# A change to a kernel

A Trainium2 kernel in raw Bass. Each change is traced through the code before it is run; then its result is given, and at the end why.

## The inputs

From the reference program:

~~~python
D_MODEL = 1024
BATCH = 1
SEQ = 256
DEPTH = 1
HEAD_DIM = 64
N_MOBA_HEADS = 6
N_DIFF_HEADS = 6
N_SB_HEADS = 6
DIFF_QK_DIM = HEAD_DIM // 2
MOBA_BLOCK = 256
MOBA_TOPK = 3
MOBA_Q_CHUNK = 64
Q_BLOCK = 128
D_FF = 2816
N_BRANCH = 3
LN_EPS = 1e-5
SUBLN_EPS = 1e-5
MOBA_W = N_MOBA_HEADS * HEAD_DIM
DIFF_QK_W = N_DIFF_HEADS * 2 * DIFF_QK_DIM
DIFF_V_W = N_DIFF_HEADS * HEAD_DIM
SB_W = N_SB_HEADS * HEAD_DIM
IN_SIZES = (MOBA_W, MOBA_W, MOBA_W, DIFF_QK_W, DIFF_QK_W, DIFF_V_W, SB_W, SB_W, SB_W, N_BRANCH * D_MODEL)
N_IN = 3 * MOBA_W + 2 * DIFF_QK_W + DIFF_V_W + 3 * SB_W + N_BRANCH * D_MODEL
F32 = jnp.float32
DEPTH_2 = 2
N_A_LAYERS = DEPTH_2 // 2
N_B_LAYERS = DEPTH_2 - N_A_LAYERS
CONV_WIDTH = 3
N_HEADS = 16
HEAD_DIM_2 = D_MODEL // N_HEADS
N_KV_GROUPS = 4
HEADS_PER_GROUP = N_HEADS // N_KV_GROUPS
CMP_BLOCK = 32
CMP_STRIDE = 16
CMP_HIDDEN = 4 * HEAD_DIM_2
SEL_BLOCK = 64
N_SELECT = 16
WINDOW = 512
N_KV_SLOTS = 6
QUERY_CHUNK = 32
EPS = 1e-6
def setup_inputs(seed=0):
    out = dict(first_inputs(seed))
    for name, value in second_inputs(seed + 1).items():
        if name != "x":
            out[name + "_2"] = value
    return out
def setup_inputs(seed=0):
    import zlib
    import numpy as np
    out = dict(_drawn_inputs(seed))
    spreads = {}
    factors = {'b_gate': 8.0,
     'diff_lambda': 3.325,
     'diff_subln_g': 8.0,
     'ffn_norm_2': 3.505,
     'kv_norm_2': 8.0,
     'cmp_pos_2': 2.876,
     'cmp_b1_2': 41.066,
     'k_norm_2': 8.0,
     'q_norm_2': 8.0}
    for name, (base, spread) in spreads.items():
        noise = np.random.default_rng([zlib.crc32(name.encode()), seed]).standard_normal(out[name].shape)
        drawn = base * np.exp(spread * noise) if base else spread * noise
        out[name] = __import__('jax').numpy.asarray(drawn.astype(out[name].dtype))
    for name, factor in factors.items():
        out[name] = (out[name] * factor).astype(out[name].dtype)
    return out
~~~

## The kernel

This version passes the check below. Parts that the changes do not touch are left out, as marked.

~~~python
from contextlib import ExitStack
import concourse.bass as bass
from concourse import mybir
F32 = mybir.dt.float32
F32R = mybir.dt.float32r
BF16 = mybir.dt.bfloat16
ALU = mybir.AluOpType
ACT = mybir.ActivationFunctionType
AX = mybir.AxisListType
P = 128
D = 1024
KC = D // P
S = 256
NT = S // P
# ... lines 15 to 17 left out
SLOTS = 6
# ... lines 19 to 22 left out
BW = 384
BC = BW // P
BRANCH_HEADS = BW // HD
# ... lines 26 to 33 left out
GROUPS = 4
# ... lines 35 to 46 left out
def two_block_kernel(nc, t, out):
# ... lines 48 to 51 left out
    with ExitStack() as ctx:
# ... lines 53 to 84 left out
        X_PLACES = [(0, 0, bank[4]), (1, 0, bank[5]), (0, 1, bank[6]), (1, 1, bank[7])]
        MERGED_FIRST = [(0, 0, bank[6]), (1, 0, bank[7]), (0, 1, bank[0]), (1, 1, bank[1])]
        qk, v_mix, _, oT_hi, oT_lo, gates, b_gate, prob, probT, far, tmp, o_norm = layer_memory([
# ... lines 88 to 97 left out
        o_of = [o_norm[:, 1, :], gain[:, 2, S:2 * S]]
# ... lines 99 to 130 left out
        _, hT_hi, hT_lo, silu, h = layer_memory([
# ... lines 132 to 134 left out
        conv_v, conv_a, conv_c, conv_y, _, yT_hi, yT_lo, conv_b = layer_memory([
# ... lines 136 to 143 left out
        loaded_x = [[sem(f"loaded_x{i}_{half}") for half in range(2)] for i in range(NT)]
# ... lines 145 to 174 left out
        o_normed = sem("o_normed")
# ... lines 176 to 179 left out
        merged = sem("merged")
# ... lines 181 to 219 left out
        cmp_masked = sem("cmp_masked")
# ... lines 221 to 245 left out
        attended = sem("attended")
# ... lines 247 to 285 left out
        def has_ln(n):
            return n in ln_row
        def has_rms(n):
            return n in rms_of and n < last
# ... lines 290 to 300 left out
        rows_before = [NT * sum(has_rms(m) and phases[m] != KV for m in range(n)) for n in range(len(phases) + 1)]
        def normed_before(n):
            return NT * (ln_uses[n] + rms_uses[n])
        def normed_at(n, tt, which=None):
            kinds = [k for k, there in ((LN, has_ln(n)), (RMS, has_rms(n))) if there]
# ... lines 306 to 308 left out
        HEADS = BRANCH_HEADS
        MOBA, DIFF, STICK = range(3)
        QKV = {"q, k of moba": ([(0, 256), (256, 256)], 4, 0), "k of moba, q of diff": ([(512, 256), (1152, 256)], 4, 4),
# ... lines 312 to 315 left out
        TILES = [("v of moba, sb",), ("v of diff",), ("q, k of moba",), ("k of moba, q of diff",), ("q, k of diff",),
                 ("gate", MOBA, 0), ("gate", MOBA, 1), ("q, k of sb",), ("branch", MOBA, 0), ("branch", MOBA, 1),
                 ("k, v of sb",), ("gate", DIFF, 0), ("gate", DIFF, 1), ("branch", DIFF, 0), ("branch", DIFF, 1),
                 ("gate", STICK, 0), ("gate", STICK, 1), ("branch", STICK, 0), ("branch", STICK, 1)]
        MIX_SLABS = [(i, kh) for i, what in enumerate(TILES[:16]) for kh in range(1 if what[0] == "branch" else 2)]
        MIX_SLABS += [(16, 0), (17, 0), (16, 1), (18, 0)]
        STEPS = [8] + [1] * 8 + [2] + [1] * 6 + [2, 1, 1] + [4]
        MIX_LEAD = 5
        ROUND = [range(sum(STEPS[:i]), sum(STEPS[:i + 1])) for i in range(len(STEPS))]
        assert ROUND[-1].stop == len(MIX_SLABS) and len(STEPS) == 3 * HEADS + 2
        DIFF_GATED = 14
        MOBA_GATED = MIX_SLABS.index((TILES.index(("gate", MOBA, 1)), 1))
        def low_of(u, behind):
            at = ROUND[u][-1 if behind else 0] + MIX_LEAD
            return at - 1 if (u, behind) in ((9, True), (14, False)) or 10 <= u < 14 else at
        def ended_at(u):
# ... lines 332 to 339 stand in the diff
            return [bank[2 * (tile % 2)], bank[2 * (tile % 2) + 1]]
        def pair_reads(tile):
            return 2 * (tile // 2)
        def ends(d):
            tile, kh = MIX_SLABS[d]
            return tile if kh == 1 or TILES[tile][0] == "branch" else None
        def branch_slab(b, half):
            return MIX_SLABS.index((TILES.index(("branch", b, half)), 0))
        def before(u):
            return u if u // HEADS == DIFF or u == 2 * HEADS else u - 1
# ... lines 350 to 358 left out
        UNITS = 2 * GROUPS
        Q_IN = [[0, 1], [6, 7]]
        Q_T = [[1, 2], [6, 7]]
        SCORES = [[3, 4, 5], [0, 1, 2]]
# ... lines 363 to 388 left out
        def _(sp):
            def load(k, pieces):
# ... lines 391 to 393 left out
                for dst, src in pieces(slot):
                    sp.dma_start(dst, src).then_inc(arrived[slot], 32 // len(pieces(slot)))
            def columns(w, kh, spans, width=512):
                def pieces(slot):
                    dst = raw[:, slot, 0:4 * width].rearrange("p (k n) -> p k n", k=4)
# ... lines 399 to 421 left out
            def opening_part(kh, chunks, done):
                dst = raw[:, kh, :].rearrange("p (k n) -> p k n", k=4)
                for at, w in ((0, ffn_weights(0)[0]), (256, ffn_weights(0)[1])):
                    sp.dma_start(dst[:, chunks, at:at + 256], half_rows(w, kh)[:, chunks, 0:256]).then_inc(done, 16)
# ... lines 426 to 433 left out
            for n, kind in enumerate(phases):
                s0 = first_slab[n]
                if kind == FFN:
                    gate, up, down = ffn_weights(ffn_number[n])
                    def gate_up(j, kh):
                        def pieces(slot):
                            dst = raw[:, slot, :].rearrange("p (k n) -> p k n", k=4)
# ... lines 441 to 463 left out
                elif kind == MIXER:
                    w = t["w_in"][0]
                    for d, (tile, kh) in enumerate(MIX_SLABS):
                        what = TILES[tile]
# ... lines 468 to 474 left out
                        elif what[0] == "branch":
                            wb = t[("w_br_moba", "w_br_diff", "w_br_sb")[what[1]]][0]
                            src = wb[:, what[2] * 512:(what[2] + 1) * 512].rearrange("(k p) n -> p k n", p=P)
                            def pieces(slot):
                                dst = raw[:, slot, 0:BC * 512].rearrange("p (k n) -> p k n", k=BC)
# ... lines 480 to 497 left out
                elif kind == KV:
# ... lines 499 to 502 left out
                    for kv in range(2):
                        for part in range(2):
                            src = t["cmp_w1_2"][kv, part * 1024:(part + 1) * 1024, :].rearrange("(k p) n -> p k n", p=P)
                            def pieces(slot):
                                dst = raw[:, slot, :].rearrange("p (k n) -> p k n", k=8)
# ... lines 508 to 530 left out
        def _(pool):
# ... lines 532 to 598 left out
        def _(act):
            def split(k):
                if k >= TOTAL:
                    return
                slot, width = k % SLOTS, width_of(k)
                act.wait_ge(arrived[slot], 32 * (k // SLOTS + 1))
                nc.scalar.activation(w_hi[:, slot, 0:width], raw[:, slot, 0:width], ACT.Copy).then_inc(high_ready, 1)
            highs = [0]
            def split_to(k):
                while highs[0] <= k:
                    split(highs[0])
                    highs[0] += 1
# ... lines 611 to 657 left out
            for n, kind in enumerate(phases):
                s0 = first_slab[n]
                if kind == MIXER:
                    def tile_out(tile):
                        what = TILES[tile]
                        if what[0] in QKV:
                            _, blocks, first = QKV[what[0]]
                            act.wait_ge(slab_used, s0 + MIX_SLABS.index((tile, 1)) + 1)
                            if what[0] == "k, v of sb":
                                nc.scalar.activation(v_mix[:, :, 2 * BW:2 * BW + 256], pair_of(tile)[1][:].rearrange("p (t n) -> p t n", t=NT),
                                                     ACT.Copy).then_inc(pair_read[tile % 2], 1)
                            for i in range(blocks // 2):
                                at, src = first + 2 * i, pair_of(tile)[i][:].rearrange("p (k m) -> p k m", k=2)
                                queries = min(2, max(0, 4 * BC + BC - at)) if at >= 4 * BC else 0
# ... lines 672 to 676 left out
                    def sigmoids(tile):
                        what = TILES[tile]
                        if what[0] == "gate" and what[2] == 1:
# ... lines 680 to 686 stand in the diff
                            act.wait_ge(gate_sum, 4 * b + 2 * half + tt + 1)
                            nc.scalar.activation(g, g, ACT.Sigmoid).then_inc(gated, 1)
                    def logs_of(u):
                        p, z, k = prob[:, u % 2, :], bank[4 + u % 2][:, 0:BW], 3 * (u - 2 * HEADS)
# ... lines 691 to 697 left out
                    def weights_of(u):
                        b = u // HEADS
# ... lines 700 to 719 left out
                    def pair_out(p, src):
                        b = p // BC
                        if b > 0:
                            act.wait_ge(slab_used, s0 + branch_slab(b - 1, 1) + 1)
                        nc.scalar.activation(oT_hi[:, p % BC, :], src, ACT.Copy).then_inc(oT_high, 1)
                    def pair_begins(p):
# ... lines 726 to 731 left out
                        nc.scalar.activation(o_of[p % 2], bank[7][:, 0:S], ACT.Copy).then_inc(o_copied, 1)
                        act.wait_ge(o_copied, k + 1)
                        nc.scalar.activation(ms_of[p % 2], o_of[p % 2], ACT.Square).then_inc(o_square, 1)
                    def pair_roots(p):
                        k = p - BC
                        act.wait_ge(o_spread, k + 1)
                        if k > 0:
                            act.wait_ge(o_normed, k)
                        nc.scalar.activation(o_root, ms_of[p % 2], ACT.Ln).then_inc(o_log, 1)
                        act.wait_ge(o_log, k + 1)
                        nc.scalar.activation(o_root, o_root, ACT.Exp, scale=-0.5).then_inc(o_rstd, 1)
                    def tiles(i, leave):
                        for d in ROUND[i]:
                            if ends(d) is not None:
                                leave(ends(d))
                    split_to(s0 + 2 + MIX_LEAD)
                    tile_out(TILES.index(("q, k of moba",)))
                    split_to(s0 + 4 + MIX_LEAD)
                    nc.scalar.preload_act_table_set("natural_log_exp_and_others")
                    weights_of(0)
                    split_to(s0 + 5 + MIX_LEAD)
                    tile_out(TILES.index(("k of moba, q of diff",)))
                    split_to(s0 + 7 + MIX_LEAD)
                    for u in range(3 * HEADS):
                        ended, behind = ended_at(u), normed_pair(u)
                        early = behind is not None and u >= 2 * HEADS
                        if early:
                            act.wait_ge(o_normed, behind - BC + 1)
                            pair_out(behind, o_of[behind % 2])
                        tiles(u + 1, tile_out)
                        transposed(u)
                        if u + 1 == 2 * HEADS:
                            logs_of(u + 1)
                            logs_of(u + 2)
                        if ended is not None and ended // BC == DIFF:
# ... lines 767 to 785 stand in the diff
                            split_to(s0 + ROUND[u + 1][-1] + MIX_LEAD)
                    pair_begins(3 * BC - 1)
                    gate_half(STICK, 0)
                    split_to(s0 + 34)
                    evacuate_input(inputs_before(n) + 1, MERGED_FIRST[0:2])
                    gate_half(STICK, 1)
# ... lines 792 to 860 left out
                if kind == NSA:
# ... lines 862 to 888 left out
                    def transposed_weights(w):
                        act.wait_ge(selT_psum, w + 1)
                        if w >= 2:
                            act.wait_ge(sel_out, w - 1)
                        for b in range(2):
                            ins = nc.scalar.activation(sel_pT[:, w % 2, b, :], bank[SCORES[w % 2][b]][:], ACT.Copy)
                        ins.then_inc(selT_act, 1)
# ... lines 896 to 898 left out
                    transposed_weights(0)
                    exponentials(1)
                    transposed_weights(1)
# ... lines 902 to 912 stand in the diff
                            split_to(s0 + 7)
                        transposed_weights(w)
                    evacuate_input(inputs_before(n) + 1, HALVES_FIRST)
# ... lines 916 to 964 left out
        def _(dve):
# ... lines 966 to 970 left out
            def split(k):
                if k >= TOTAL:
                    return
                slot, width = k % SLOTS, width_of(k)
                dve.wait_ge(high_ready, k + 1)
                nc.vector.tensor_tensor(w_lo[:, slot, 0:width], raw[:, slot, 0:width],
                                        w_hi[:, slot, 0:width].bitcast(F32), ALU.subtract).then_inc(low_ready, 1)
            lows = [0]
            def split_to(k):
                while lows[0] <= k:
                    split(lows[0])
                    lows[0] += 1
# ... lines 983 to 1085 left out
            for n, kind in enumerate(phases):
                s0 = first_slab[n]
                if kind == MIXER:
                    def tile_out(tile):
                        what, src = TILES[tile], pair_of(tile)
# ... lines 1091 to 1097 left out
                        elif what[0] == "gate":
                            _, b, half = what
# ... lines 1100 to 1102 left out
                            if b > 0:
                                dve.wait_ge(merged, 4 * b)
# ... lines 1105 to 1108 left out
                        elif what[0] == "branch":
                            _, b, half = what
                            at = slice(half * 512, (half + 1) * 512)
                            dve.wait_ge(slab_used, s0 + branch_slab(b, half) + 1)
                            for tt in range(NT):
                                dve.wait_ge(gated, 4 * b + 2 * half + tt + 1)
                                y = z_sb[:, tt, at]
                                if b == MOBA:
                                    nc.vector.tensor_tensor(y, gates[:, tt, at], src[tt][:], ALU.mult).then_inc(merged, 1)
                                else:
                                    dve.wait_ge(merged, 4 * b)
                                    step(nc.vector.tensor_tensor(gates[:, tt, at], gates[:, tt, at], src[tt][:], ALU.mult))
                                    nc.vector.tensor_tensor(y, y, gates[:, tt, at], ALU.add).then_inc(merged, 1)
                            dve.wait_ge(merged, 4 * b + 2 * half + 2)
                            nc.vector.engine_nop().then_inc(pair_read[tile % 2], 2)
                    def maxima_of(u):
                        b, hd = u // HEADS, u % HEADS
# ... lines 1126 to 1144 left out
                    def weights_of(u):
                        b = u // HEADS
                        if b == STICK:
                            p, z = prob[:, u % 2, :], bank[4 + u % 2][:, 0:BW]
                            dve.wait_ge(logs, 3 * (u - 2 * HEADS) + 3)
# ... lines 1150 to 1173 left out
                    def pair_spread(p):
                        dve.wait_ge(o_sums, p - BC + 1)
                        nc.vector.tensor_scalar(ms_of[p % 2], bank[7][:, S:2 * S], 1.0 / HD, SUBLN_EPS, ALU.mult, ALU.add).then_inc(o_spread, 1)
                    def pair_norm(p):
                        o = o_of[p % 2]
                        dve.wait_ge(o_rstd, p - BC + 1)
                        step(nc.vector.tensor_tensor(near_one, o_root, o_root, ALU.mult))
                        step(nc.vector.scalar_tensor_tensor(out=near_one, in0=near_one, scalar=-0.5, in1=ms_of[p % 2], op0=ALU.mult, op1=ALU.mult))
                        step(nc.vector.scalar_tensor_tensor(out=near_one, in0=near_one, scalar=1.5, in1=o_root, op0=ALU.add, op1=ALU.mult))
                        nc.vector.scalar_tensor_tensor(out=o, in0=o, scalar=out_gain, in1=near_one,
                                                       op0=ALU.mult, op1=ALU.mult).then_inc(o_normed, 1)
                    def pair_out(p, src):
                        dve.wait_ge(oT_high, p + 1)
                        nc.vector.tensor_tensor(oT_lo[:, p % BC, :], src, oT_hi[:, p % BC, :].bitcast(F32), ALU.subtract)\
                            .then_inc(oT_ready, 1)
                    diff_branch = TILES.index(("branch", DIFF, 0))
                    def tiles(i):
# ... lines 1191 to 1203 left out
                    for u in range(3 * HEADS):
                        ended, behind = ended_at(u), normed_pair(u)
                        early = behind is not None and u >= 2 * HEADS
                        if early:
                            pair_norm(behind)
                            pair_out(behind, o_of[behind % 2])
                        tiles(u + 1)
                        if summed_at(u) is not None:
                            pair_spread(summed_at(u))
                        if 0 < u < 2 * HEADS - 1:
                            maxima_of(u + 1)
                        if u + 1 == 2 * HEADS:
                            weights_of(u + 1)
                            weights_of(u + 2)
                        if behind is not None and not early:
                            pair_norm(behind)
                        if u > 0 and (behind is None or early) and MOBA_GATED not in ROUND[u]:
                            split_to(s0 + low_of(u, False))
                        if u + 1 < 2 * HEADS:
                            weights_of(u + 1)
                        if behind is not None and not early:
                            pair_out(behind, o_of[behind % 2])
                        if u == DIFF_GATED:
                            split_to(s0 + low_of(u, True))
# ... lines 1228 to 1233 stand in the diff
                            split_to(s0 + low_of(u, True))
                    pair_out(3 * BC - 1, bank[7][:, 0:S])
                    split_to(s0 + 33)
                    tile_out(TILES.index(("branch", STICK, 0)))
                    split_to(s0 + 34)
                    tile_out(TILES.index(("gate", STICK, 1)))
                    evacuate_input(inputs_before(n) + 1, MERGED_FIRST[0:2])
                    tile_out(TILES.index(("branch", STICK, 1)))
# ... lines 1242 to 1347 left out
                if kind == NSA:
# ... lines 1349 to 1382 left out
                    def row_maxima(w):
                        dve.wait_ge(sel_scored, w + 1)
                        if w >= 2:
                            dve.wait_ge(sel_exped, w - 1)
                        for b in range(3):
                            heads = 4 if b == 0 else 2
                            to = sel_max[:, w % 2, 0:4] if b == 0 else sel_max[:, w % 2, 2 + 2 * b:4 + 2 * b]
                            ins = nc.vector.tensor_reduce(to, bank[SCORES[w % 2][b]][:].rearrange("p (r m) -> p r m", r=heads), AX.X, ALU.max)
                        step(ins)
                        nc.vector.tensor_scalar(sel_max[:, w % 2, :], sel_max[:, w % 2, :], -1.0, None, ALU.mult).then_inc(sel_neg, 1)
                    def transposed_weights(w):
                        dve.wait_ge(selT_psum, w + 1)
                        if w >= 2:
                            dve.wait_ge(sel_out, w - 1)
                        nc.vector.tensor_copy(sel_pT[:, w % 2, 2, :], bank[SCORES[w % 2][2]][:]).then_inc(selT_dve, 1)
                    def weigh(w):
                        pair, rest, branch = w // 4, (w // 2) % 2, 1 + w % 2
                        dve.wait_ge(sel_exped, w + 1)
                        dve.wait_ge(branch_gates, 1)
                        step(nc.vector.reciprocal(sel_sum[:, w % 2, :, :], sel_sum[:, w % 2, :, :]))
                        gate = branch_gate[:].rearrange("p t (q g e r c) -> p t q g e r c", q=2, g=2, e=2, c=3)[:, :, pair, :, rest, :, branch]
                        nc.vector.tensor_tensor(sel_coef[:, w % 2, :, :].rearrange("p t (g r) -> p t g r", g=2),
                                                sel_sum[:, w % 2, :, :].rearrange("p t (g r) -> p t g r", g=2), gate, ALU.mult).then_inc(sel_weighed, 1)
                    def add_unit(w):
                        dve.wait_ge(sel_weighed, w + 1)
                        dve.wait_ge(sel_out, w + 1)
                        z_w = unit_columns(z_sb[:], w)
                        if w == 0:
                            for tt in range(NT):
                                for i in (0, 2):
                                    at = slice(tt * PER_GROUP + i, tt * PER_GROUP + i + 2)
                                    each = sel_coef[:, 0, tt, i:i + 2].unsqueeze(2).to_broadcast([P, 2, HD])
                                    ins = nc.vector.tensor_tensor(z_w[:, tt, i // 2, :].rearrange("p (r d) -> p r d", d=HD),
                                                                  bank[6][:].rearrange("p (r d) -> p r d", d=HD)[:, at, :], each, ALU.mult)
                            ins.then_inc(attended, 1)
                            dve.wait_ge(attended, 1)
                            return
                        each = sel_coef[:, w % 2, :, :].rearrange("p t r -> p (t r)").unsqueeze(2).to_broadcast([P, NT * PER_GROUP, HD])
                        step(nc.vector.tensor_tensor(sel_add[:].rearrange("p (r d) -> p r d", d=HD),
                                                     bank[6 + w % 2][:].rearrange("p (r d) -> p r d", d=HD), each, ALU.mult))
                        nc.vector.tensor_tensor(z_w, z_w, sel_add[:].rearrange("p (t g n) -> p t g n", t=NT, g=2), ALU.add).then_inc(attended, 1)
                        dve.wait_ge(attended, w + 1)
# ... lines 1425 to 1436 left out
                    row_maxima(1)
                    transposed_weights(0)
                    weigh(0)
                    top, total = cmp_row[:, 0, :, :], cmp_row[:, 1, :, :]
                    def masked(j):
# ... lines 1442 to 1448 left out
                        ins.then_inc(cmp_masked, 1)
                    dve.wait_ge(cmp_masks, 1)
                    masked(0)
                    row_maxima(2)
                    transposed_weights(1)
                    masked(1)
                    dve.wait_ge(cmp_masked, 2)
                    step(nc.vector.tensor_reduce(top, cmp_l, AX.X, ALU.max))
                    nc.vector.tensor_tensor(cmp_l, cmp_l, per_head(top), ALU.subtract).then_inc(cmp_shifted, 1)
                    weigh(1)
                    add_unit(0)
# ... lines 1460 to 1462 left out
                    dve.wait_ge(branch_gates, 1)
                    gate = branch_gate[:].rearrange("p t (h c) -> p t h c", c=3)[:, :, :, 0]
                    step(nc.vector.tensor_tensor(total, total, gate, ALU.mult))
# ... lines 1466 to 1471 stand in the diff
                        dve.wait_ge(cmp_out, tt + 1)
                        first = bank[CMP_OUT[0]][:].rearrange("p (g r n) -> p g r n", g=2, r=2)
                        z_of = z_sb[:, tt, 0:2 * S].rearrange("p (g r n) -> p g r n", g=2, r=2)
# ... lines 1475 to 1490 stand in the diff
                        if w <= 5:
                            split_to(s0 + w + 2)
                        if w + 2 < UNITS:
                            row_maxima(w + 2)
                    evacuate_input(inputs_before(n) + 1, HALVES_FIRST[0:2])
                    add_unit(UNITS - 1)
                    evacuate_input(inputs_before(n) + 1, HALVES_FIRST[2:4], 2)
                    boundary(n, 1.0, s0 + 8)
                if kind == FFN:
# ... lines 1500 to 1522 left out
                    def tile(j):
                        if 0 < j <= token_tiles(n):
                            hidden(j - 1)
# ... lines 1526 to 1532 stand in the diff
                        for tt in range(NT):
                            dve.wait_ge(silu_ready, 2 * FT * f + 2 * j + tt + 1)
                            nc.vector.tensor_tensor(h[:, tt, :], silu[:, tt, :], bank[2 * (j % 2) + tt][:, 256:512],
# ... lines 1536 to 1562 left out
        def _(pe):
# ... lines 1564 to 1582 left out
            def project(n, s0, slabs, lhs_hi, lhs_lo, ready, second_free=None, behind_first=None):
# ... lines 1584 to 1614 left out
                for tt in range(NT):
                    for d in range(first, slabs):
                        between = None
                        if tt == 0:
                            ready(d)
                        elif d == slabs - 1 and n < last:
                            between = lambda: next_input(n + 1, 0)
# ... lines 1622 to 1630 left out
            def feature_slab(k, kh, banks, blocks):
# ... lines 1632 to 1640 left out
                for c in range(4):
                    for fb in range(blocks):
                        at, o = slice(fb * P, (fb + 1) * P), banks[fb // 2][:, (fb % 2) * S:(fb % 2 + 1) * S]
# ... lines 1644 to 1653 left out
            def slab_high(k, kh, width, at, dst, shared=False, tiles=range(NT), between=None):
                hi, lo = slab_view(k % SLOTS, 4, width)
                each = [(c, tt, slice(tt * P, (tt + 1) * P)) for c in range(4) for tt in tiles]
                pe.wait_ge(high_ready, k + 1)
                for c, tt, toks in each:
                    nc.tensor.matmul(dst(tt), xT_hi[:, 4 * kh + c, toks], hi[:, c, at], start=kh == 0 and c == 0 and not (shared and tt),
                                     stop=False, skip_group_check=True)
                if between:
                    between()
                for c, tt, toks in each:
                    nc.tensor.matmul(dst(tt), xT_lo[:, 4 * kh + c, toks], hi[:, c, at], start=False, stop=False, skip_group_check=True)
            def slab_low(k, kh, width, at, dst, tiles=range(NT)):
                hi, lo = slab_view(k % SLOTS, 4, width)
                pe.wait_ge(low_ready, k + 1)
                for c in range(4):
                    for tt in tiles:
# ... lines 1670 to 1677 stand in the diff
                for hb in range(2):
                    ins = nc.tensor.transpose(hidden_of(kv, hb), hid_row[:, kv, hb * P:(hb + 1) * P], ident[0:CMP_ROWS, 0:CMP_ROWS])
                ins.then_inc(hidT_psum, 1)
            def compressed():
# ... lines 1682 to 1692 left out
            def gates_in(half, kh, tt):
                ins = token_slab(first_slab[CONV_AT] + 2 * half + kh, kh, 512, slice(0, 512), lambda tt: bank[2 * half + tt][:], tiles=[tt])
# ... lines 1695 to 1702 left out
            def x_input(place):
                tt, q, _ = X_PLACES[place]
# ... lines 1705 to 1713 left out
            def second_products():
                hi, lo = slab_view(1, 4, 512)
                for done, chunks in ((second_high, range(0, 2)), (high_ready, range(2, 4))):
                    pe.wait_ge(done, 2 if done is high_ready else 1)
# ... lines 1718 to 1722 left out
                slab_low(1, 1, 512, slice(0, 512), lambda tt: bank[tt][:]).then_inc(slab_used, 1)
# ... lines 1724 to 1748 left out
            for n, kind in enumerate(phases):
                s0 = first_slab[n]
                if kind == FFN:
# ... lines 1752 to 1756 left out
                    def hidden(j):
# ... lines 1758 to 1760 left out
                        dst = hidden_bank(n, j)[:].rearrange("p (c m) -> p c m", c=2)
# ... lines 1762 to 1822 left out
                    elif has_ln(n - 1) and has_rms(n - 1):
# ... lines 1824 to 1835 left out
                        for kh in range(2):
                            slab_low(s0 + 2 + kh, kh, 512, slice(0, 512), lambda tt: bank[2 + tt][:]).then_inc(slab_used, 1)
                    else:
                        by_token(n, [first_tiles(j, kh) for j in range(2) for kh in range(2)], 2 if not has_ln(n - 1) else 3)
# ... lines 1840 to 1855 left out
                            nc.tensor.transpose(bank[7][:, 0:ROWS], z_sb[0:ROWS, 0, 0:P], ident[0:ROWS, 0:ROWS]).then_inc(cols_psum, 1)
                    for j in range(3, FT):
                        tile(j)
# ... lines 1859 to 1871 stand in the diff
                            hi, lo = slab_view(k % SLOTS, BC, 512)
                            for c in range(BC):
                                for tt in range(NT):
                                    toks = slice(tt * P, (tt + 1) * P)
                                    ins = product(banks[tt][:], oT_hi[:, c, toks], oT_lo[:, c, toks], hi[:, c, :], lo[:, c, :],
                                                  c == 0, c == BC - 1)
                        else:
                            spans, blocks, _ = QKV[what[0]]
                            width = sum(c for _, c in spans)
                            if blocks:
                                ins = feature_slab(k, kh, banks, blocks)
                            if blocks == 2:
                                ins = token_slab(k, kh, width, slice(256, 512), lambda tt: banks[1][:, tt * 256:(tt + 1) * 256], True)
                            if blocks == 0:
                                ins = token_slab(k, kh, width, slice(0, width), lambda tt: banks[tt][:, 0:width], tiles=tokens)
                        if NT - 1 in tokens:
                            ins.then_inc(slab_used, 1)
                    def projected(name):
                        tile = TILES.index((name,))
                        pe.wait_ge(pair_read[tile % 2], pair_reads(tile) + 2)
                    def head_rows(u, m=0):
                        b, hd = u // HEADS, u % HEADS
                        rows_at = slice(HD * (hd % 2) + 32 * m, HD * (hd % 2) + 32 * m + (32 if b == DIFF else HD))
                        return qk[rows_at, 2 * BC * b + hd // 2, :], qk[rows_at, 2 * BC * b + BC + hd // 2, :]
                    def two_maps(u):
                        if before(u) > 0:
                            pe.wait_ge(score_read, before(u))
                        for m in range(2):
                            dst, (q, key) = bank[4 + m], head_rows(u, m)
                            nc.tensor.matmul(dst[:, ROWS_A], q[:, 0:P], key[:, 0:P], start=True, stop=True)
                            ins = nc.tensor.matmul(dst[:, ROWS_B], q[:, P:S], key, start=True, stop=True)
                        ins.then_inc(scored, 1)
                    def two_heads(u):
                        if before(u + 1) > 0:
                            pe.wait_ge(score_read, max(before(u), before(u + 1)))
                        heads = [(bank[4 + e], *head_rows(u + e)) for e in range(2)]
                        masked = u // HEADS == STICK
                        for dst, q, key in heads:
                            nc.tensor.matmul(dst[:, ROWS_B], q[:, P:S], key, start=True, stop=not masked, skip_group_check=masked)
                        for dst, q, key in heads:
                            ins = nc.tensor.matmul(dst[:, ROWS_A], q[:, 0:P], key[:, 0:P], start=not masked, stop=not masked, skip_group_check=masked)
                            if not masked:
                                ins.then_inc(scored, 1)
                        if masked:
                            for dst, q, key in heads:
                                o = dst[:].rearrange("p (r m) -> p r m", m=S)[:, :, 0:P]
                                nc.tensor.matmul(o, ident_b[:], near[:].unsqueeze(1).to_broadcast([P, 2, P]), start=False, stop=True,
                                                 skip_group_check=True).then_inc(scored, 1)
                    def transpose_weights(u):
                        side = 0 if u // HEADS == DIFF else u % 2
                        pe.wait_ge(prob_ready, u + 1)
                        if u > 0:
                            pe.wait_ge(probT_ready, u)
                        for i in range(3):
                            ins = nc.tensor.transpose(bank[6][:, i * P:(i + 1) * P], prob[:, side, i * P:(i + 1) * P], ident[:])
                        ins.then_inc(probT_psum, 1)
                    def pair_outputs(p):
                        b, hd = p // BC, 2 * (p % BC)
                        pe.wait_ge(probT_ready, 2 * p + 2)
                        if hd == 0:
                            for name in (["v of moba, sb"], ["v of diff"], ["k, v of sb"])[b]:
                                projected(name)
                        if p > 0 and (p - 1) // BC == DIFF:
                            pe.wait_ge(o_spread, p - BC)
                        elif p > 0:
                            pe.wait_ge(oT_ready, p)
                        halves = [bank[7][HD * e:HD * (e + 1), :] for e in range(2)]
                        values = [[v_mix[:, tt, b * BW + (hd + e) * HD:b * BW + (hd + e + 1) * HD] for tt in range(NT)] for e in range(2)]
                        for e in range(2):
                            nc.tensor.matmul(halves[e][:, 0:S], values[e][0], probT[:, e, 0:S], start=True, stop=False, skip_group_check=True)
                        for e in range(2):
                            nc.tensor.matmul(halves[e][:, P:S], values[e][1], probT[:, e, S:S + P], start=False, stop=True,
                                             skip_group_check=True).then_inc(o_psum, 1)
                    def square_sums(p):
                        pe.wait_ge(o_square, p - BC + 1)
                        nc.tensor.matmul(bank[7][:, S:2 * S], same_head[:], ms_of[p % 2], start=True, stop=True).then_inc(o_sums, 1)
                    by_token(n, [lambda tt, d=d: slab(d, [tt]) for d in range(4)])
                    for d in ROUND[0][4:-1]:
                        slab(d)
                    projected("q, k of moba")
                    pe.wait_ge(consts, 2)
                    two_heads(0)
                    slab(ROUND[0][-1])
                    for u in range(3 * HEADS):
# ... lines 1956 to 1961 stand in the diff
                            pair_outputs(u // 2 - 1)
                        transpose_weights(u)
                        if u == 0:
                            projected("k of moba, q of diff")
                        if u == HEADS - 1:
                            projected("q, k of diff")
                        if u == 2 * HEADS - 1:
                            projected("q, k of sb")
                            projected("k, v of sb")
                        if HEADS - 1 <= u < 2 * HEADS - 1:
# ... lines 1972 to 1982 stand in the diff
                    slab(ROUND[-1][-1])
                    def second_half():
                        pe.wait_ge(merged, 12)
# ... lines 1986 to 2045 left out
                if kind == NSA:
# ... lines 2047 to 2085 left out
                    def scores(w):
# ... lines 2087 to 2090 left out
                        banks = [bank[i] for i in SCORES[w % 2]]
# ... lines 2092 to 2105 left out
                    def transpose_weights(w):
                        pe.wait_ge(sel_exped, w + 1)
                        for b in range(3):
                            for i in range(4):
                                at = slice(i * P, (i + 1) * P)
                                ins = nc.tensor.transpose(bank[SCORES[w % 2][b]][:, at], sel_p[:, w % 2, b, at], ident[:])
                        ins.then_inc(selT_psum, 1)
                    def outputs(w):
                        values, heads = (v_sel, v_win)[w % 2], heads_of(w)
                        pe.wait_ge(selT_act, w + 1)
                        pe.wait_ge(selT_dve, w + 1)
                        if w >= 2:
                            pe.wait_ge(attended, w - 1)
                        for tt in range(NT):
                            for r in range(PER_GROUP):
                                b, at = score_place(tt, r)
                                o = bank[6 + w % 2][:, (tt * PER_GROUP + r) * HD:(tt * PER_GROUP + r + 1) * HD]
                                g = heads[r][0]
                                for key_tile in range(tt + 1):
                                    p = sel_pT[:, w % 2, b, at.start + key_tile * P:at.start + (key_tile + 1) * P]
                                    ins = nc.tensor.matmul(o, p, values[:, key_tile, g * HD:(g + 1) * HD], start=key_tile == 0, stop=key_tile == tt)
                        ins.then_inc(sel_out, 1)
# ... lines 2128 to 2141 left out
                    scores(0)
# ... lines 2143 to 2146 left out
                    scores(1)
                    transpose_weights(0)
                    pe.wait_ge(qT_ready, 4)
                    compressed_scores(0)
                    scores(2)
                    transpose_weights(1)
                    compressed_scores(1)
# ... lines 2154 to 2177 stand in the diff
                        if w + 2 < UNITS:
                            scores(w + 2)
                    outputs(UNITS - 2)
                    transpose_weights(UNITS - 1)
                    first_input = 4 * (inputs_before(n) + 1)
                    pe.wait_ge(attended, UNITS // 2)
                    transpose_input(z_sb, HALVES_FIRST[0:2])
                    outputs(UNITS - 1)
                    project(n, s0 + 4, KC // 2, xT_hi, xT_lo, lambda d: pe.wait_ge(xT_ready, first_input + (2 if d < 2 else 4)),
                            second_free=lambda: pe.wait_ge(attended, UNITS),
# ... lines 2188 to 2207 left out
~~~

## The check

Each version is built for the chip and then run in the instruction-level simulator with its race detector on. The run must end, and the outputs must be finite and agree with the reference within bounds. A version can fail by a data race, a semaphore race, a deadlock, NaN or inf, wrong values, a read of memory that it has not written, or a refusal by the build. The simulator fills memory that was never written with NaN and refuses most reads of bytes that still belong to an earlier tile.

## Change 1, to the kernel above

~~~diff
--- before.py
+++ after.py
@@ -332,8 +332,10 @@
             return u // 2 - 1 if u % 2 == 0 and u > 0 else None
         def summed_at(u):
             return (u - 3) // 2 if u % 2 == 1 and (u - 3) // 2 // BC == DIFF else None
+        LAST_NORM = 2 * BC - 1
+        LAST_NORMED = 2 * HEADS + 1
         def normed_pair(u):
-            return summed_at(u - 1) if u > 0 else None
+            return summed_at(u - 1) if u > 0 and u - 1 != LAST_NORMED else None
         def pair_of(tile):
             if tile == len(TILES) - 1:
                 return [bank[4], bank[5]]
@@ -680,7 +682,7 @@
                             if what[1] != DIFF:
                                 for half in range(2):
                                     gate_half(what[1], half)
-                            nc.scalar.preload_act_table_set("natural_log_exp_and_others")
+                                nc.scalar.preload_act_table_set("natural_log_exp_and_others")
                     def gate_half(b, half):
                         for tt in range(NT):
                             g = gates[:, tt, half * 512:(half + 1) * 512]
@@ -767,19 +769,25 @@
                             pair_begins(ended)
                         if u + 1 < 3 * HEADS:
                             weights_of(u + 1)
+                        if u == LAST_NORMED:
+                            pair_roots(LAST_NORM)
+                        if u == DIFF_GATED:
+                            for half in range(2):
+                                gate_half(DIFF, half)
+                            nc.scalar.preload_act_table_set("natural_log_exp_and_others")
                         if 2 * HEADS + 1 < u + 2 < 3 * HEADS:
                             logs_of(u + 2)
+                        if u == LAST_NORMED:
+                            act.wait_ge(o_normed, LAST_NORM - BC + 1)
+                            pair_out(LAST_NORM, o_of[LAST_NORM % 2])
                         if u > 0 and MOBA_GATED in ROUND[u]:
                             split_to(s0 + ROUND[u][-1] + MIX_LEAD)
                         if behind is not None and not early:
                             act.wait_ge(o_normed, behind - BC + 1)
                             pair_out(behind, o_of[behind % 2])
-                        if u == DIFF_GATED:
-                            for half in range(2):
-                                gate_half(DIFF, half)
                         if ended is not None and ended // BC != DIFF:
                             pair_begins(ended)
-                        if summed_at(u) is not None:
+                        if summed_at(u) is not None and u != LAST_NORMED:
                             pair_roots(summed_at(u))
                         tiles(u + 1, sigmoids)
                         if u != 3 * HEADS - 2 and MOBA_GATED not in ROUND[u + 1]:
@@ -902,11 +910,11 @@
                     exponentials(2)
                     act.wait_ge(cmp_shifted, 1)
                     nc.scalar.activation(cmp_l, cmp_l, ACT.Exp).then_inc(cmp_exped, 1)
+                    transposed_weights(2)
                     for tt in range(NT):
                         act.wait_ge(cmpT_psum, tt + 1)
                         nc.scalar.activation(cmp_pT[:, tt, :, :].rearrange("p g m -> p (g m)"), bank[CMP_OUT[tt]][:], ACT.Copy)\
                             .then_inc(cmpT_ready, 1)
-                    transposed_weights(2)
                     for w in range(3, UNITS):
                         exponentials(w)
                         if w == 3:
@@ -1228,6 +1236,9 @@
                             tile_out(diff_branch)
                         if ended is not None and ended // BC != DIFF:
                             pair_out(ended, bank[7][:, 0:S])
+                        if u == LAST_NORMED:
+                            pair_norm(LAST_NORM)
+                            pair_out(LAST_NORM, o_of[LAST_NORM % 2])
                         if 2 * HEADS + 1 < u + 2 < 3 * HEADS:
                             weights_of(u + 2)
                         if u > 0:
@@ -1466,6 +1477,7 @@
                     step(nc.vector.tensor_tensor(cmp_l, cmp_l, per_query(cmp_valid), ALU.mult))
                     nc.vector.tensor_tensor(cmp_p[:, :, :, 0:16], cmp_l, per_head(total), ALU.mult).then_inc(cmp_weighted, 1)
                     row_maxima(3)
+                    add_unit(1)
                     transposed_weights(2)
                     weigh(2)
                     def add_compressed(tt):
@@ -1475,16 +1487,19 @@
                         nc.vector.tensor_tensor(z_of[:, :, 0, :], first[:, :, 0, :], z_of[:, :, 0, :], ALU.add)
                         nc.vector.tensor_copy(z_of[:, :, 1, :], first[:, :, 1, :])
                         nc.vector.tensor_copy(z_sb[:, tt, 2 * S:4 * S], bank[CMP_OUT[1]][:]).then_inc(cmp_added, 1)
+                    row_maxima(4)
                     add_compressed(0)
+                    transposed_weights(3)
                     add_compressed(1)
+                    weigh(3)
+                    row_maxima(5)
+                    split_to(s0 + 5)
                     dve.wait_ge(cmp_added, NT)
-                    row_maxima(4)
-                    for w in range(3, UNITS):
+                    add_unit(2)
+                    for w in range(4, UNITS):
                         if w == UNITS - 1:
                             add_unit(w - 1)
                         transposed_weights(w)
-                        if w == 3:
-                            add_unit(1)
                         weigh(w)
                         if w < UNITS - 1:
                             add_unit(w - 1)
@@ -1526,7 +1541,7 @@
                         if j >= token_tiles(n):
                             feature_tile(j)
                             return
-                        if n > 0 or j > 0:
+                        if j > 0 or n > 0 and not (has_ln(n - 1) and has_rms(n - 1)):
                             split_to(s0 + 2 * j + LEAD)
                         if behind_kv(n) and j == 2:
                             keys_out(1, 6)
@@ -1670,8 +1685,8 @@
                         ins = nc.tensor.matmul(dst(tt), xT_hi[:, 4 * kh + c, tt * P:(tt + 1) * P], lo[:, c, at], start=False,
                                                stop=kh == 1 and c == 3, skip_group_check=True)
                 return ins
-            def token_slab(k, kh, width, at, dst, shared=False, tiles=range(NT)):
-                slab_high(k, kh, width, at, dst, shared, tiles)
+            def token_slab(k, kh, width, at, dst, shared=False, tiles=range(NT), between=None):
+                slab_high(k, kh, width, at, dst, shared, tiles, between)
                 return slab_low(k, kh, width, at, dst, tiles)
             def transpose_hidden(kv):
                 pe.wait_ge(hid_rows, kv + 1)
@@ -1859,13 +1874,21 @@
                     pe.wait_ge(up_joined, joined_before[n] + FT - 1 - token_tiles(n))
                     project(n, s0 + 2 * FT, FC // 2, hT_hi, hT_lo, lambda d: pe.wait_ge(hT_ready, FT * f + d + 1))
                 if kind == MIXER:
-                    def slab(d, tokens=range(NT)):
+                    def slab(d, tokens=range(NT), between=None):
                         tile, kh = MIX_SLABS[d]
                         what, k, banks = TILES[tile], s0 + d, pair_of(tile)
-                        if kh == 0 and 2 <= tile < len(TILES) - 1:
+                        behind_branch = kh == 0 and what[0] == "gate" and TILES[tile - 2][0] == "branch"
+                        if kh == 0 and 2 <= tile < len(TILES) - 1 and not behind_branch:
                             pe.wait_ge(pair_read[tile % 2], pair_reads(tile))
-                        if what[0] == "gate":
-                            ins = token_slab(k, kh, 512, slice(0, 512), lambda tt: banks[tt][:])
+                        if behind_branch:
+                            _, b, half = TILES[tile - 2]
+                            for tt in range(NT):
+                                pe.wait_ge(merged, 4 * b + 2 * half + tt + 1)
+                                slab_high(k, kh, 512, slice(0, 512), lambda tt: banks[tt][:], tiles=[tt],
+                                          between=between if tt == NT - 1 else None)
+                            ins = slab_low(k, kh, 512, slice(0, 512), lambda tt: banks[tt][:])
+                        elif what[0] == "gate":
+                            ins = token_slab(k, kh, 512, slice(0, 512), lambda tt: banks[tt][:], between=between)
                         elif what[0] == "branch":
                             pe.wait_ge(oT_ready, BC * (what[1] + 1))
                             pe.wait_ge(low_ready, k + 1)
@@ -1956,6 +1979,8 @@
                         b, hd = u // HEADS, u % HEADS
                         for d in ROUND[u + 1]:
                             slab(d)
+                            if u == 2 * HEADS + 3 and d == ROUND[u + 1][0]:
+                                two_heads(u + 1)
                         if u % 2 == 1 and (u - 3) // 2 // BC == DIFF:
                             square_sums((u - 3) // 2)
                         if u % 2 == 0 and u > 0:
@@ -1972,11 +1997,11 @@
                             two_maps(u + 1)
                         elif u == 2 * HEADS - 1:
                             two_heads(u + 1)
-                        elif hd in (0, 2):
+                        elif hd == 0 or u == 2:
                             two_heads(u + 2)
-                    pair_outputs(3 * BC - 1)
                     first_input = 4 * (inputs_before(n) + 1)
-                    for d in ROUND[-1][:-1]:
+                    slab(ROUND[-1][0], between=lambda: pair_outputs(3 * BC - 1))
+                    for d in ROUND[-1][1:-1]:
                         slab(d)
                     pe.wait_ge(merged, 10)
                     transpose_input(z_sb, MERGED_FIRST[0:2])
@@ -2154,24 +2179,25 @@
                     pe.wait_ge(cmp_masked, 1)
                     outputs(0)
                     scores(3)
+                    pe.wait_ge(cmp_masked, 2)
+                    outputs(1)
+                    transpose_weights(2)
                     pe.wait_ge(cmp_weighted, 1)
-                    pe.wait_ge(attended, 1)
                     for tt in range(NT):
+                        pe.wait_ge(attended, tt + 1)
                         for g in range(GROUPS):
                             p = cmp_p[:, tt, PER_GROUP * g:PER_GROUP * (g + 1), :].rearrange("p r n -> p (r n)")
                             ins = nc.tensor.transpose(bank[CMP_OUT[tt]][:, g * P:(g + 1) * P], p, ident[:])
                         ins.then_inc(cmpT_psum, 1)
-                    transpose_weights(2)
+                    scores(4)
                     pe.wait_ge(cmpT_ready, NT)
                     compressed_out(0)
-                    scores(4)
+                    transpose_weights(3)
                     pe.wait_ge(cmp_added, 1)
                     compressed_out(1)
-                    transpose_weights(3)
+                    scores(5)
                     pe.wait_ge(cmp_added, NT)
-                    outputs(1)
                     outputs(2)
-                    scores(5)
                     for w in range(4, UNITS - 1):
                         transpose_weights(w)
                         outputs(w - 1)
~~~

### Trace

1. Hunks in order.
- `LAST_NORM = 5`, `LAST_NORMED = 13`; `normed_pair(14)` becomes None.
- ScalarE `sigmoids`: the table preload moves inside `what[1] != DIFF`.
- ScalarE mixer loop: at u=13 `pair_roots(5)` and `pair_out(5)` move; at u=14 `gate_half(DIFF, ...)` goes ahead of `logs_of(16)`, with a preload behind it.
- ScalarE NSA: `transposed_weights(2)` goes ahead of the two `cmp_pT` copies.
- VectorE mixer: `pair_norm(5)`, `pair_out(5)` at u=13, ahead of `weights_of(15)`.
- VectorE NSA: `add_unit(1)`, `row_maxima(4)`, `row_maxima(5)`, `transposed_weights(3)`, `weigh(3)`, `add_unit(2)` reordered; the loop starts at 4.
- VectorE FFN: the split at j=0 is skipped after a phase with both norms.
- PE: `between` added to `token_slab` and `slab`; gate slabs behind a branch wait on `merged` instead of `pair_read`.
- PE: `two_heads(16)` moves from u=14 to u=15; `pair_outputs(8)` moves inside slab 28.
- PE NSA: `outputs(1)`, transposes and scores reordered; `attended` wait per tt.

2. Slab map. `STEPS` gives ROUND[0]=0..7, ROUND[1..8]=8..15, ROUND[9]=16,17, ROUND[10..15]=18..23, ROUND[16]=24,25, ROUND[17]=26, ROUND[18]=27, ROUND[19]=28..31. Tiles 13 and 14 (branch DIFF) are slabs 24, 25; tile 12 is 22, 23; tile 15 is 26, 27; tile 16 is 28 and 30.

3. Does pair 5 at u=13 form a cycle? PE at u=13 runs slab 22, `square_sums(5)` (needs `o_square` 3, from ScalarE `pair_begins(5)` at u=12, `ended_at(12)=5`), then transposes unit 13. VectorE runs `pair_spread(5)` on `o_sums` 3. ScalarE runs `weights_of(14)`, then `pair_roots(5)`: `o_spread` 3, and `o_normed` 2 from VectorE's `pair_norm(4)` at u=12. ScalarE then does `logs_of(15)`, then waits `o_normed` 3. VectorE's `pair_norm(5)` needs only `o_rstd` 3, so it precedes that; its `pair_out(5)` needs `oT_high` 6, which ScalarE gives. `weights_of(15)` then needs `logs`, already given. No cycle. The counts stay in order: pairs 4, 5, 6.

4. Old u=14 early path: does it now run twice? `normed_pair(14)` calls `summed_at(13)` only when u-1 != 13, so it is None. VectorE's `split_to(low_of(14, False))` ran under `early` and now runs under `behind is None`. ScalarE skips `pair_roots(summed_at(13))` later, so there is one call. `oT_hi[:, 2, :]` is guarded inside `pair_out` by `slab_used` for MOBA's slab 17.

5. Can `two_heads(16)` at u=15 starve someone? ScalarE at u=14 does `weights_of(15)`, gates, then `logs_of(16)`, which must now see PE past slab 24. Slab 24 needs `oT_ready` 6 (VectorE u=13), `low_ready` s0+25 (`low_of(13, False)` = 25) and `pair_read[1]` 12 (tile 11, read at VectorE u=12). VectorE at u=14 runs `tile_out(diff_branch)`, needing slab 24 and `gated` 5, 6. The gates now precede `logs_of(16)` on ScalarE; their `gate_sum` 8 comes from `tiles(15)` at the head of VectorE's u=14. `two_heads(16)` waits `score_read` 16, units up to 15, whose last shown reader is VectorE `weights_of(15)` at u=13. ScalarE then waits slab 25 through the guard in `pair_out` for pair 6; slab 25 needs `pair_read[0]` 14 from tile 12. All precede. The loop closes without a deadlock.

6. Were the other `two_heads` calls kept? Now u=0, 2, 12 give 2, 4, 14, and u=11 gives 12, u=15 gives 16. Units 16 and 17 are scored once. `scored` stays ordered.

7. `merged` for `pair_read`. Gate tiles with a branch two before: 11 (behind 9), 15 (behind 13), 16 (behind 14). Waits: slab 20 on 3, 4; slab 26 on 5, 6; slab 28 on 7, 8. VectorE's branch code increments once per tt in this order, after its product has read `src[tt]`; for DIFF a `step` stands between product and add. Bank parity agrees: tile 11, 13, 15 in banks 2, 3; 14, 16 in 0, 1. tt 0 writes one bank while VectorE may read the other, which is a different bank and no collision under the Trainium skill's "PSUM — Partial Sum Buffer". `start` holds at c=0 of each tt. `slab_low` finishes both and one `slab_used` increment follows.

8. `pair_outputs(8)` inside slab 28: the high products need `merged` 8 from VectorE u=15, before `probT_ready` 18. Low of 28 exists (`low_of(17, False)` = 31). It writes bank 7, the open gate group lies in banks 0, 1. `start` clears only its own bank's bits. Fine.

9. Tables: after the DIFF sigmoids the preload names `natural_log_exp_and_others`, ahead of `logs_of(16)`. The MOBA preload stays after its gates.

10. NSA, PE order: outputs0, scores3, outputs1, T2, cmp transposes, scores4, compressed_out0, T3, compressed_out1, scores5, outputs2, T4, outputs3. `outputs(1)` needs `selT` 2 on both sides, present. VectorE's `add_unit(1)` needs `sel_out` 2: issued before PE waits on `cmp_weighted`, so no cycle. Transpose tt=1 waits `attended` 2. `CMP_OUT` is in left out lines; the old waits (`attended` 1, then `cmp_added` before `outputs(1)`) fit banks 6, 7 in that order, but this is not printed.

11. Continue. ScalarE T2 needs `selT_psum` 3, `sel_out` 1; then copies cmpT 1, 2; then exponentials(3). `scores(4)` needs T2's evacuations, which VectorE and ScalarE do before anything that waits on scores4. VectorE `row_maxima(4)` needs `sel_scored` 5; `add_compressed(0)` needs compressed_out0; T3 needs `selT_psum` 4, `sel_out` 2; `add_compressed(1)` needs compressed_out1, released by `cmp_added` 1. `row_maxima(5)` needs scores5, whose evacuations of T3 precede. `add_unit(2)` needs outputs2, after `cmp_added` 2. Trip w=4: T4 `sel_out` 3, `add_unit(3)` from outputs3, `row_maxima(6)` from scores6. Trip w=7: `add_unit(6)`, T7, weigh(7), as before. Each unit is added once.

12. Buffers: `weigh(3)` overwrites `sel_coef` slot 1 after `add_unit(1)`; `weigh(4)` slot 0 after `add_unit(2)`. Values: units 0 and 1 share pair 0, rest 0, so `add_unit(1)` adds onto columns that `add_unit(0)` set, and `add_compressed` adds to r=0 and copies elsewhere. Unit 2 touches rest 1 after both copies. Correct sums. `sel_add` is now written while `cmp_p` is still unread; whether they share bytes is in left out lines.

13. FFN skip at j=0: tile 0 needs the lows of s0 and s0+1, which must come from `boundary`; its body is left out. PE's slab_low of s0+2 comes after part of that branch left out. Undetermined by the printed text. The added `split_to(s0 + 5)` in NSA replaces trip w=3's call exactly.

14. Weighing: every printed chain closes. The riskiest new access is the tt=1 compressed transpose into the bank that unit 1's output used, closed by `pe.wait_ge(attended, tt + 1)`. Remaining risk: a deadlock from the skipped low split, or an alias of `sel_add`. The forecast is a pass.

Verdict before the run: it passes the check (chance of passing: 77 in 100).

### Result

The version passed the check. It also gave the right result on a Trainium2 chip.

## Why change 1 passed

A near version deadlocked:

~~~text
DeadlockException: Deadlock detected!
simulate(): machine quiescent with 20 timeline(s) still parked — deadlock:
  core 0 I-1525: parked on SemWait { wait: SyncWait { sync_type: semaphore, id: 137, ant_name: Some("o_psum"), wait_mode: sem_ge_imm, wait_value: Some(18), wait_reg: None }, receive_overhead_ns: 4 }
  core 0 I-276: parked on SemWait { wait: SyncWait { sync_type: semaphore, id: 108, ant_name: Some("slab_used"), wait_mode: sem_ge_imm, wait_value: Some(63), wait_reg: None }, receive_overhead_ns: 0 }
[cut]
~~~

From that version to this one:

~~~diff
--- before.py
+++ after.py
@@ -1885,5 +1885,6 @@
                             for tt in range(NT):
                                 pe.wait_ge(merged, 4 * b + 2 * half + tt + 1)
-                                slab_high(k, kh, 512, slice(0, 512), lambda tt: banks[tt][:], tiles=[tt])
+                                slab_high(k, kh, 512, slice(0, 512), lambda tt: banks[tt][:], tiles=[tt],
+                                          between=between if tt == NT - 1 else None)
                             ins = slab_low(k, kh, 512, slice(0, 512), lambda tt: banks[tt][:])
                         elif what[0] == "gate":
~~~

The easiest thing to break was the last pair output. The change deletes the direct call `pair_outputs(3 * BC - 1)` and hands it to `slab(ROUND[-1][0], between=...)`.

`ROUND[-1][0]` is slab 28, which is tile 16 at `kh` 0, a gate. `TILES[14]` is a branch, so `behind_branch` holds and `token_slab(..., between=between)` is not reached. The callback survives only through `between=between if tt == NT - 1 else None` in that arm, and it fires once, at tt=1.

The near version lacked that argument, so the closure was accepted and never called. The code gives the count: pairs 0 to 8 each add two to `o_psum`, which makes 18. Without pair 8 it stops at 16, and the message shows a wait for `o_psum` 18 parked. The waiter is likely ScalarE's `pair_begins(3 * BC - 1)`, whose wait is left out. Pair 8's `oT_hi` and `oT_lo` then never come, so slab 29 stays on `oT_ready` 9. The `slab_used` 63 wait is likely a consequence.

With the line, the call precedes its dependants. Its matmuls write bank 7, while the open gate group is in banks 0 and 1. The Trainium skill's "PSUM — Partial Sum Buffer" limits a first matmul's clearing to its own bank.

The trace in hindsight. The forecast was right. Step 8 decided the place: it put `pair_outputs(8)` inside slab 28 and checked banks and waits. Step 7 had found that slab 28 takes the branch-behind path, but neither step quoted the argument that forwards `between` there, which is the exact risk. Steps 10, 12 and 13 rested on left-out lines: the value of `CMP_OUT`, a possible alias of `sel_add` with `cmp_p`, and the lows for FFN tile 0. The pass shows that none of these made this version fail in the simulator, and the chip run gave the right result. It does not print those lines.

To carry over. When a direct call is replaced by a callback passed through a function with several arms, find the arm that the actual argument takes and check that it invokes the callback once, then count the increments that the moved call supplies.
